# A change to a kernel

A Trainium2 kernel in raw Bass. Each change is traced through the code before it is run; then its result is given, and at the end why.

## The inputs

From the reference program:

~~~python
D_MODEL = 1024
BATCH = 1
SEQ = 512
DEPTH = 1
CHUNK = 64
HEAD_DIM = 64
D_MIX = D_MODEL
LRU_WIDTH = D_MIX // 2
LRU_BLOCKS = LRU_WIDTH // HEAD_DIM
LRU_BLOCK_DIM = LRU_WIDTH // LRU_BLOCKS
CONV_WIDTH = 4
LRU_C = 8.0
SWA_HEADS = D_MIX // 4 // HEAD_DIM
SWA_KV_HEADS = max(SWA_HEADS // 2, 1)
SWA_GROUP = SWA_HEADS // SWA_KV_HEADS
SWA_WIDTH = SWA_HEADS * HEAD_DIM
WINDOW = 128
SWA_NW = WINDOW // CHUNK
SB_HEADS = D_MIX // 4 // HEAD_DIM
SB_WIDTH = SB_HEADS * HEAD_DIM
SB_BLOCK = 128
SPLIT_SIZES = (LRU_WIDTH, LRU_WIDTH, SWA_WIDTH, SWA_KV_HEADS * HEAD_DIM, SWA_KV_HEADS * HEAD_DIM, SB_WIDTH, SB_WIDTH, SB_WIDTH)
PROJ_WIDTH = sum(SPLIT_SIZES)
NUM_BUCKETS = 32
MAX_DISTANCE = 128
N_EXPERTS = 32
TOP_K = 4
D_EXPERT = D_MODEL
SWIGLU_ALPHA = 1.702
SWIGLU_LIMIT = 7.0
MOE_BLOCK = 256
DN_ALPHA = (2 * DEPTH) ** 0.25
DN_BETA = (8 * DEPTH) ** -0.25
LN_EPS = 1e-5
RMS_EPS = 1e-6
kernel_name = 'hybrid_lru_swa_stickbreak_moe_deepnorm'
def setup_inputs(seed: int = 0) -> dict:
    key = jax.random.key(seed)
    k = jax.random.split(key, 32)
    L, D = DEPTH, D_MODEL
    def nrm(i, shape, scale):
        return scale * jax.random.normal(k[i], shape, jnp.float32)
    u = jax.random.uniform(k[31], (L, LRU_WIDTH), jnp.float32, 0.9, 0.999)
    a0 = u ** (1.0 / LRU_C)
    lru_lambda = jnp.log(a0) - jnp.log1p(-a0)
    return {
        'x': nrm(0, (BATCH, SEQ, D), 1.0),
        'ln_in_g': 1.0 + nrm(1, (D,), 0.02),
        'ln_in_b': nrm(2, (D,), 0.02),
        'rel_bias': nrm(3, (NUM_BUCKETS, SWA_HEADS), 0.5),
        'w_in': nrm(4, (L, D, PROJ_WIDTH), D ** -0.5),
        'b_in': nrm(5, (L, PROJ_WIDTH), 0.01),
        'conv_w': nrm(6, (L, CONV_WIDTH, LRU_WIDTH), CONV_WIDTH ** -0.5),
        'conv_b': nrm(7, (L, LRU_WIDTH), 0.01),
        'w_rg_a': nrm(8, (L, LRU_BLOCKS, LRU_BLOCK_DIM, LRU_BLOCK_DIM), LRU_BLOCK_DIM ** -0.5),
        'b_rg_a': nrm(9, (L, LRU_WIDTH), 0.01),
        'w_rg_x': nrm(10, (L, LRU_BLOCKS, LRU_BLOCK_DIM, LRU_BLOCK_DIM), LRU_BLOCK_DIM ** -0.5),
        'b_rg_x': nrm(11, (L, LRU_WIDTH), 0.01),
        'lru_lambda': lru_lambda,
        'sinks': nrm(12, (L, SWA_HEADS), 0.5),
        'grp_gain': 1.0 + nrm(13, (L, D_MIX), 0.02),
        'w_out': nrm(14, (L, D_MIX, D), DN_BETA * D_MIX ** -0.5),
        'b_out': nrm(15, (L, D), 0.01),
        'ln1_g': 1.0 + nrm(16, (L, D), 0.02),
        'ln1_b': nrm(17, (L, D), 0.02),
        'w_router': nrm(18, (L, D, N_EXPERTS), D ** -0.5),
        'b_router': nrm(19, (L, N_EXPERTS), 0.01),
        'w_exp_in': nrm(20, (L, N_EXPERTS, D, 2 * D_EXPERT), D ** -0.5),
        'b_exp_in': nrm(21, (L, N_EXPERTS, 2 * D_EXPERT), 0.01),
        'w_exp_out': nrm(22, (L, N_EXPERTS, D_EXPERT, D), DN_BETA * D_EXPERT ** -0.5),
        'b_exp_out': nrm(23, (L, N_EXPERTS, D), 0.01),
        'ln2_g': 1.0 + nrm(24, (L, D), 0.02),
        'ln2_b': nrm(25, (L, D), 0.02),
    }
def setup_inputs(seed=0):
    import zlib
    import numpy as np
    out = dict(_drawn_inputs(seed))
    spreads = {}
    factors = {'b_rg_a': 24.066,
     'b_rg_x': 8.0,
     'sinks': 7.746,
     'grp_gain': 3.163,
     'b_out': 3.976,
     'b_router': 3.049,
     'b_exp_in': 8.0,
     'b_exp_out': 8.0,
     'ln2_g': 8.094,
     'ln2_b': 7.99}
    for name, (base, spread) in spreads.items():
        noise = np.random.default_rng([zlib.crc32(name.encode()), seed]).standard_normal(out[name].shape)
        drawn = base * np.exp(spread * noise) if base else spread * noise
        out[name] = jnp.asarray(drawn.astype(out[name].dtype))
    for name, factor in factors.items():
        out[name] = (out[name] * factor).astype(out[name].dtype)
    return out
~~~

## The kernel

This version passes the check below. Parts that the changes do not touch are left out, as marked.

~~~python
import math
from contextlib import ExitStack
import concourse.bass as bass
import numpy as np
from concourse import mybir
F32 = mybir.dt.float32
F32R = mybir.dt.float32r
BF16 = mybir.dt.bfloat16
I32 = mybir.dt.int32
ALU = mybir.AluOpType
ACT = mybir.ActivationFunctionType
AX = mybir.AxisListType
P = 128
SEQ = 512
D = 1024
NT = SEQ // P
KD = D // P
LRU_TILES = 4
CHUNK = 64
NCH = SEQ // CHUNK
BKT = 32
NREL = 192
E = 32
TOPK = 4
F = 1024
SLOTS = 128
ALPHA_DN = 2.0 ** 0.25
LN_EPS = 1e-5
RMS_EPS = 1e-6
SW_ALPHA = 1.702
SW_LIMIT = 7.0
NEG = -1e30
MORE_PER_EXPERT = SEQ // SLOTS - 1
def most_over():
    best = 0
    for k in range(1, MORE_PER_EXPERT + 1):
        n = min(E, SEQ * TOPK // (SLOTS * k + 1))
        left = min(SEQ * TOPK - n * (SLOTS * k + 1), SEQ) if n < E else 0
        best = max(best, n * k + max(left - 1, 0) // SLOTS)
    return best
OVER = most_over()
RAW = 12
PARTS = 4
CW = 2048
MIX_CHUNKS = 13
IN_CHUNKS = KD
OUT_CHUNKS = KD // 2
EXP_CHUNKS = IN_CHUNKS + OUT_CHUNKS
PICK_AT = 2
PICKED = 9
SLOTS_AT = 9
BEHIND = 3
AHEAD = min(PARTS - 1, OUT_CHUNKS)
WIN_ORDER = [0, 1, 6, 7, 8, 4, 5, 2, 3]
IN_JOBS = [("x0", "x1"), ("x2", "x3"), ("bq0", "bq1"), ("bk0", "bk1"), ("bv0", "bv1"), ("sq0", "sq1"),
           ("sk", "sv"), ("g0", "g1"), ("g2", "g3")]
MIX_RAW = 4
C_ID = 0
C_TRI = C_ID + P
C_STRICT = C_TRI + P
C_ONES = C_STRICT + P
C_IOTA = C_ONES + P
C_REL = C_IOTA + P
C_EIOTA = C_REL + NREL
C_TOK = C_EIOTA + E
C_DUMP = C_TOK + NT * PICKED
C_NEG_DUMP = C_DUMP + 1
C_EPS = C_NEG_DUMP + 1
NCONST = C_EPS + 1
V_BIN = 0
V_CONVW = 18
V_CONVB = V_CONVW + 16
V_BA = V_CONVB + 4
V_BX = V_BA + 4
V_LAM = V_BX + 4
V_GAIN = V_LAM + 4
V_SINK = V_GAIN + 8
V_LNG = V_SINK + 2
V_LNB = V_LNG + KD
NVEC = V_LNB + KD
KEYS = [512, 384, 256, 128]
KOFF = [0, 512, 896, 1152]
KALL = 1280
def t5_buckets():
    rel = np.arange(NREL) - (P - 1)
    nb = BKT // 2
    exact = nb // 2
    n = np.abs(rel)
    nf = np.maximum(n, 1).astype(np.float32)
    large = exact + (
        np.log(nf / np.float32(exact)) / np.float32(math.log(P / exact)) * np.float32(nb - exact)
    ).astype(np.int32)
    large = np.minimum(large, nb - 1)
    return np.where(rel > 0, nb, 0) + np.where(n < exact, n, large)
def is_first(v):
    return isinstance(v, int) and v == 0
# ... lines 97 to 113 left out
GROUPS = [(512, (0, 1, 2, 3)), (256, (4, 5)), (256, (6, 7))]
def jobs(*names):
    return [("job", name) for name in names]
STEPS = (jobs("x0") + [("rel", 0)] + jobs("x1", "x2", "x3", "bq0", "r0", "r1", "r2", "r3", "bq1")
# ... lines 118 to 124 left out
JOBS = [name for what, name in STEPS if what == "job"]
JOB = {name: n for n, name in enumerate(JOBS)}
DONE_WITH = [max(JOB[name] for name in names) + 1 for names in IN_JOBS]
def hybrid_layer(nc, t, out):
    ctx = ExitStack()
    with ctx:
        def sem(name):
            return ctx.enter_context(nc.semaphore(name))
        def sb(name, shape, dt=F32, where=ctx):
            return where.enter_context(nc.sbuf_tensor(name, shape, dt))
        def dram(name, shape, dt=F32):
            return nc.dram_tensor(name, shape, dt, kind="Internal").ap()
# ... lines 137 to 140 left out
        psum = ctx.enter_context(nc.psum_tensor("banks", [P, 8, 512], F32))
# ... lines 142 to 153 left out
        def mb(name, shape, dt=F32):
            return sb(name, shape, dt, mix)
# ... lines 156 to 201 left out
        def in_slots(*shape):
            nonlocal used
            n = int(np.prod(shape))
            part = spare[:, used:used + n]
            used += n
            assert used <= spare.shape[1]
            if len(shape) == 2:
                return part.rearrange("p (a b) -> p a b", a=shape[0])
            return part.rearrange("p (a b c) -> p a b c", a=shape[0], b=shape[1])
# ... lines 211 to 264 left out
        def wide(v):
            return bass.AP(tensor=v.tensor, offset=v.offset, ap=[[0, P], [1, D]])
        w_in, w_out = t["w_in"], t["w_out"]
        def mixer_chunk(g):
            if g < 9:
                src, c = w_in, WIN_ORDER[g]
            else:
                src, c = w_out, g - 9
            return src[:, 256 * c:256 * c + 256].rearrange("(k p) n -> p k n", p=P)
        def stream(turn, c0):
            return c0 + EXP_CHUNKS * turn
        def raw_full(turn, c0):
            return 16 * (c0 // RAW + 1) + 16 * (EXP_CHUNKS // RAW) * turn
        def mixer_raw(g):
            return raw[:, g % MIX_RAW, :].rearrange("p (k n) -> p k n", k=KD)
        with mix, nc.Block() as block:
# ... lines 281 to 290 left out
                def ahead(q):
                    e, c = divmod(q, IN_CHUNKS)
                    sp.dma_start(raw[:, q, :], t["w_exp_in"][e, P * c:P * c + P, :]).then_inc(raw_in[q], 16)
# ... lines 294 to 317 left out
            def _(act):
# ... lines 319 to 333 left out
                for k in range(KD):
                    act.wait_ge(hT_ready, k + 1)
                    act.activation(hT[:, k, :], psum[:, k, :], ACT.Identity, scale=vec[:, V_LNG + k:V_LNG + k + 1],
                                   bias=vec[:, V_LNB + k:V_LNB + k + 1]).then_inc(hT_copied, 1)
                act.wait_ge(small_ready, 1)
                act.activation(sp_b[:, :], sp_a[:, :], ACT.Exp, scale=-1.0).then_inc(sp_exp, 1)
                act.wait_ge(zeroed, 1)
                def job(name):
# ... lines 342 to 393 left out
                    else:
                        dst = (t_a if c % 2 == 0 else t_x)[:, c // 2, :]
                        last = act.activation(dst, bank, ACT.Tanh, scale=0.5, bias=half_b[:, c:c + 1])
                    last.then_inc(job_copied, 1)
                def load_biases(h):
                    for m in range(3):
                        act.dma_start(bsrc[E * m:E * m + E, :], t["b_exp_in"][:, F * h:F * h + F]).then_inc(bsrc_in, 16)
                for what, n in STEPS:
# ... lines 402 to 412 left out
                    elif what == "z":
# ... lines 414 to 423 left out
                        act.drain()
                        act.activation(lg, lg, ACT.Ln, bias=1.0).then_inc(z_logs, 1)
                    elif what == "s":
                        act.wait_ge(sums_used, n + 1)
# ... lines 428 to 431 left out
                    elif what == "lru" and n == 0:
# ... lines 433 to 437 left out
                        for c in range(LRU_TILES):
# ... lines 439 to 442 left out
                            act.activation(conv_in[:, c, 0:SEQ], t_a[:, c, :], ACT.Tanh, scale=pos_hs[:, c:c + 1],
                                           bias=pos_hs[:, c:c + 1])
                            act.drain()
                            act.activation(t_a[:, c, :], t_a[:, c, :], ACT.Exp, scale=neg_hs[:, c:c + 1],
                                           bias=neg_hs[:, c:c + 1]).then_inc(lru_exp, 1)
                    elif what == "lru" and n == 1:
                        for c in range(LRU_TILES):
# ... lines 450 to 452 left out
                    elif what == "window":
                        act.wait_ge(win_max, 1)
                        for m in range(16):
                            act.activation(prob[:, m, :], prob[:, m, :], ACT.Exp, bias=nmx[:, m:m + 1],
                                           accum_out=psums[:, m:m + 1])
                        for j in range(2):
                            last = act.activation(esink[:, 8 * j:8 * j + 8], nmx[:, 8 * j:8 * j + 8], ACT.Exp,
                                                  bias=vec[:, V_SINK + j:V_SINK + j + 1])
                        last.then_inc(win_exp, 1)
                        load_biases(0)
# ... lines 463 to 484 left out
            def _(pool):
# ... lines 486 to 501 left out
                def split_biases(h):
# ... lines 503 to 505 left out
                    for m in range(1, 3):
                        for k in range(m, 3):
                            rows = slice(E * k, E * k + E)
                            pool.drain()
                            pool.tensor_tensor(bsrc[rows, :], bsrc[rows, :], parts[rows, :], ALU.subtract)
# ... lines 511 to 531 left out
            def _(dve):
                def normalise(i):
                    dve.wait_ge(std_ready, i + 1)
                    dve.reciprocal(rstd[:, i:i + 1], rstd[:, i:i + 1])
                    dve.drain()
                    dve.tensor_scalar(x[:, i, :], x[:, i, :], mv[:, i, 0:1], rstd[:, i:i + 1], ALU.subtract,
                                      ALU.mult).then_inc(xn_ready, 1)
# ... lines 539 to 552 left out
                dve.drain()
                dve.tensor_tensor(sp_a[:, :], sp_b[:, :], lam, ALU.max).then_inc(small_ready, 1)
                dve.tensor_scalar(sp_d[:, :], lam, -1.0, 0.0, ALU.mult, ALU.max)
                dve.tensor_scalar(q8[:, 0:2], vec[:, V_BIN + 8:V_BIN + 10], 0.125, None, ALU.mult)
                dve.tensor_scalar(q8[:, 2:4], vec[:, V_BIN + 12:V_BIN + 14], 0.125, None, ALU.mult)
# ... lines 558 to 581 left out
                def group_norm(g):
                    dve.wait_ge(job_copied, JOB[f"q{g}"] + 1)
                    dve.reciprocal(rms[g], rms[g])
                    dve.drain()
                    for c in GROUPS[g][1]:
                        dve.scalar_tensor_tensor(y[:, c, :], y[:, c, :], vec[:, V_GAIN + c:V_GAIN + c + 1],
                                                 rms[g], ALU.mult, ALU.mult).then_inc(yn_ready, 1)
                for what, n in STEPS:
                    if what == "z":
                        dve.wait_ge(z_logs, n + 1)
                        dve.scalar_tensor_tensor(lg, z, 0.0, lg, ALU.max, ALU.add)
                        dve.drain()
                        for b in range(NT):
# ... lines 595 to 621 left out
                    elif what == "window":
# ... lines 623 to 632 left out
                        dve.drain()
                        dve.tensor_reduce(mx[:, :], prob[:, :, :], AX.X, ALU.max)
                        dve.drain()
                        for j in range(2):
                            last = dve.tensor_scalar(nmx[:, 8 * j:8 * j + 8], mx[:, 8 * j:8 * j + 8],
                                                     vec[:, V_SINK + j:V_SINK + j + 1], -1.0, ALU.max, ALU.mult)
                        last.then_inc(win_max, 1)
                        dve.wait_ge(win_exp, 1)
# ... lines 641 to 699 left out
                for k in range(TOPK):
                    dve.tensor_reduce(top[:, :, k], left[:, :, :], AX.X, ALU.max)
                    dve.drain()
                    dve.tensor_tensor(cand[:, :, :], left[:, :, :], top[:, :, k:k + 1].broadcast_to([P, NT, E]),
# ... lines 704 to 706 left out
                    dve.drain()
                    dve.tensor_reduce(best[:, :], cand[:, :, :], AX.X, ALU.max)
                    dve.drain()
                    dve.tensor_tensor(pick[:, k, :, :], cand[:, :, :], best[:, :].unsqueeze(2).broadcast_to([P, NT, E]),
# ... lines 711 to 715 left out
                dve.tensor_copy(hot_b[:, :, :], hot[:, :, :]).then_inc(hot_ready, 1)
                dve.tensor_tensor(gsum[:, :], top[:, :, 0], top[:, :, 0], ALU.max)
                dve.drain()
                dve.tensor_tensor(top[:, :, :], top[:, :, :], gsum[:, :].unsqueeze(2).broadcast_to([P, NT, TOPK]),
# ... lines 720 to 750 left out
            def _(pe):
# ... lines 752 to 821 left out
                def logits(h):
                    pe.wait_ge(job_copied, JOB["bk1"] + 1)
                    if h:
                        pe.wait_ge(sums_used, h)
                    else:
                        pe.wait_ge(rel_copied, 1)
                    for b in range(NT):
                        o = psum[:, 4 + min(b, 2), (256 if b == 3 else 0):(256 if b == 3 else 0) + KEYS[b]]
                        last = pe.matmul(o, sbk[:, h // 2, P * b:P * b + P], sbq[:, h, P * b:SEQ], start=True, stop=True)
                    last.then_inc(z_ready, 1)
                def suffix_sums(h):
                    pe.wait_ge(sp_ready, h + 1)
                    for j in range(NT):
                        base = 256 if j == 3 else 0
                        for b in range(j, NT):
                            o = psum[:, 4 + min(j, 2), base + P * (b - j):base + P * (b - j) + KEYS[b]]
                            last = pe.matmul(o, tri if b == j else ones, lg[:, KOFF[b]:KOFF[b] + KEYS[b]],
                                             start=(b == j), stop=(b == NT - 1))
                    last.then_inc(sums_ready, 1)
                def values(h):
                    pe.wait_ge(w_ready, h + 1)
                    pe.wait_ge(job_copied, JOB["bv1"] + 1)
                    if h == 2:
                        pe.wait_ge(av_copied, 1)
                    for b in range(NT):
                        last = pe.matmul(psum[:, 7, P * b:SEQ], vpad[:, b, h, :], z[:, KOFF[b]:KOFF[b] + KEYS[b]],
                                         start=(h % 2 == 0 and b == 0), stop=(h % 2 == 1 and b == NT - 1))
                    if h % 2:
                        last.then_inc(av_ready, 1)
# ... lines 851 to 879 left out
                def turn_h1(i):
                    pe.wait_ge(h1_ready, i + 1)
                    if i:
                        pe.wait_ge(h1T_copied, i)
                    for k in range(KD):
                        last = pe.transpose(psum[:, 4 + k // 4, P * (k % 4):P * (k % 4) + P], x[:, i, P * k:P * k + P], ident)
                    last.then_inc(h1T_ready, 1)
                def route(i):
                    pe.wait_ge(h1T_copied, i + 1)
                    pe.wait_ge(rt_in, 32)
                    o = psum[:, 6, E * i:E * i + E]
                    for k in range(KD):
                        pe.matmul(o, h1T[:, k, P * i:P * i + P], w_rt[:, k, :], start=(k == 0), stop=False)
                    last = pe.matmul(o, ones[0:1, :], b_rt[:, :], start=False, stop=True)
                    if i == NT - 1:
                        last.then_inc(rt_ready, 1)
# ... lines 896 to 917 left out
        def eb(name, shape, dt=F32):
            return sb(name, shape, dt, ex)
# ... lines 920 to 926 left out
        glu_lin = eb("glu_lin", [P, 2 * F])
        glu, lin = glu_lin[:, 0:F], glu_lin[:, F:2 * F]
        ye = eb("ye", [P, D])
        sig = ye
# ... lines 931 to 933 left out
        rank_e = eb("rank_e", [P, NT])
        bias_in = eb("bias_in", [P, 512], BF16)
        one_row = eb("one_row", [P, SLOTS], BF16)
        gateT = eb("gateT", [P, P])
        b_out = eb("b_out", [P, D])
        slot_f = eb("slot_f", [P, 4])
        src_row = eb("src_row", [P, 1], I32)
        dst_row = eb("dst_row", [P, BEHIND + 1], I32)
        slot = eb("slot", [P, BEHIND + 1, 2])
        moving = eb("moving", [P, BEHIND, 2])
        extra = eb("extra", [P, E])
        reach = eb("reach", [P, E])
        e_one = eb("e_one", [P, E])
        ov_hot, ov_tmp = (v[:, 0:OVER * E].rearrange("p (n e) -> p n e", e=E) for v in (glu, lin))
        ov_e = eb("ov_e", [P, OVER])
        ov_base = eb("ov_base", [P, OVER + 1])
        ov_int = eb("ov_int", [P, OVER + 1], I32)
        slots_picked, sel_ready = sem("slots_picked"), sem("sel_ready")
        slots_ready, gathered = sem("slots_ready"), sem("gathered")
        bias_in_ready, one_ready = sem("bias_in_ready"), sem("one_ready")
        b_out_in, gateT_ready, gateT_copied = sem("b_out_in"), sem("gateT_ready"), sem("gateT_copied")
        offer_ready, offer_copied, offer_out = sem("offer_ready"), sem("offer_copied"), sem("offer_out")
        hi_done, chunk_used = sem("hi_done"), sem("chunk_used")
        xT_ready, x_hi_done, x_lo_done = sem("xT_ready"), sem("x_hi_done"), sem("x_lo_done")
        hidden_ready, glu_ready, sig_ready, act_ready = (
            sem("hidden_ready"), sem("glu_ready"), sem("sig_ready"), sem("act_ready"))
        aT_ready, a_hi_done, a_lo_done = sem("aT_ready"), sem("a_hi_done"), sem("a_lo_done")
        lin_ready = sem("lin_ready")
        y_scaled, scattered = sem("y_scaled"), sem("scattered")
        over_ready, pool_steps = sem("over_ready"), sem("pool_steps")
        offer = [glu, lin, ye[:, :], ye[:, :]]
        MAIN = EXP_CHUNKS * E
        def begins(e):
            return IN_CHUNKS + EXP_CHUNKS * (e - 1)
        with ex, nc.Block() as block:
            @block.sync
            def _(sp):
                def load(src, turn, c0):
                    s = c0 % RAW
                    dst = raw[:, s, :]
                    if len(src.shape) == 3:
                        dst = dst.rearrange("p (k n) -> p k n", k=2)
                    sp.wait_ge(lo_done, stream(turn, c0) - (RAW - 1))
                    sp.dma_start(dst, src).then_inc(raw_in[s], 16)
                def first_matrix(e, c):
                    return t["w_exp_in"][e, P * c:P * c + P, :]
                def second_matrix(e, c):
                    return t["w_exp_out"][e, 2 * P * c:2 * P * c + 2 * P, :].rearrange("(k p) n -> p k n", p=P)
                def rows(w, e, r0, n):
                    return w[bass.ds(e, 1), r0:r0 + n, :].rearrange("a r n -> (a r) n")
                def bias(v, e):
                    if not is_first(v):
                        sp.wait_ge(hidden_ready, v)
                    for n in range(4):
                        src = bias_dram[bass.ds(e, 1), n, :, :].rearrange("a m c -> (a m) c")
                        sp.dma_start(bias_in[32 * n:32 * n + 3, :], src).then_inc(bias_in_ready, 16)
                bias(0, 0)
                for i in range(NT):
                    sp.dma_start(b_out[E * i:E * i + E, :], t["b_exp_out"]).then_inc(b_out_in, 16)
                half = RAW - IN_CHUNKS
                with sp.Fori(1, E - 1) as i:
                    for c in range(half, IN_CHUNKS):
                        load(rows(t["w_exp_in"], i, P * c, P), i - 1, begins(1) + c)
                    for c in range(OUT_CHUNKS):
                        src = rows(t["w_exp_out"], i - 1, 2 * P * c, 2 * P).rearrange("(k p) n -> p k n", p=P)
                        load(src, i - 1, begins(1) + IN_CHUNKS + c)
                    for c in range(half):
                        load(rows(t["w_exp_in"], i + 1, P * c, P), i - 1, begins(2) + c)
                    bias(i, i)
                for c in range(half, IN_CHUNKS):
                    load(first_matrix(E - 1, c), 0, begins(E - 1) + c)
                bias(E - 1, E - 1)
                for e in (E - 2, E - 1):
                    for c in range(OUT_CHUNKS):
# ... lines 1008 to 1011 left out
                with sp.If(more > 0):
                    with sp.Fori(0, OVER) as n:
                        e = sp.value_load(ov_int[0:1, bass.ds(n, 1)], min_val=0, max_val=E - 1)
                        bias(E + n, e)
                        for c in range(EXP_CHUNKS):
                            if c < IN_CHUNKS:
# ... lines 1018 to 1025 left out
            def _(act):
                def part(turn, c0):
                    act.wait_ge(raw_in[c0 % RAW], raw_full(turn, c0))
                    if c0 >= PARTS:
                        act.wait_ge(chunk_used, stream(turn, c0) - (PARTS - 1))
                    act.activation(hi[:, c0 % PARTS, :], raw[:, c0 % RAW, :], ACT.Copy).then_inc(hi_done, 1)
                def x_part(v):
                    act.wait_ge(xT_ready, v + 1)
                    act.activation(x_hi[:, :, :], psum[:, 6:8, :].rearrange("p a (b s) -> p (a b) s", s=SLOTS),
                                   ACT.Copy).then_inc(x_hi_done, 1)
                def a_part(v):
                    act.wait_ge(aT_ready, v + 1)
                    act.activation(a_hi[:, :, :], psum[:, 6:8, :].rearrange("p a (b s) -> p (a b) s", s=SLOTS),
                                   ACT.Copy).then_inc(a_hi_done, 1)
                def sigmoid(v, out):
                    act.wait_ge(glu_ready, v + 1)
                    if not is_first(out):
                        act.wait_ge(scattered, 16 * out)
                    act.activation(sig[:, :], glu[:, :], ACT.Sigmoid, scale=SW_ALPHA).then_inc(sig_ready, 1)
                def scale_y(v, turn, c0, col, used):
                    act.wait_ge(chunk_used, stream(turn, c0) + OUT_CHUNKS)
                    if not is_first(v):
                        act.wait_ge(scattered, 16 * v)
                    act.wait_ge(act_ready, used)
                    act.activation(ye[:, :].rearrange("p (a n) -> p a n", a=2), psum[:, 4:6, :], ACT.Copy,
                                   scale=slot[:, col, 1:2]).then_inc(y_scaled, 1)
# ... lines 1052 to 1067 left out
                def step(i, last=False):
                    for c in range(AHEAD, IN_CHUNKS + AHEAD):
                        if c == PARTS + 2 and isinstance(i, int) and i == 1:
                            a_part(0)
                        part(i - 1, begins(1) + c)
                    for c in range(IN_CHUNKS + AHEAD, EXP_CHUNKS + AHEAD):
                        part(i - 1, begins(1) + c)
                        if c == IN_CHUNKS + AHEAD:
                            sigmoid(i, i - 1)
                            x_part(i + 1)
                    scale_y(i - 1, i - 1, begins(1) + IN_CHUNKS, BEHIND - 1 if last else BEHIND, i + 1)
                    a_part(i)
# ... lines 1080 to 1100 left out
            def _(pool):
                def held():
                    pool.sem_inc(pool_steps, 1)
                def pick(v, e, base=None):
                    if v is not None:
                        pool.wait_ge(slots_picked, v)
                        held()
                    pool.tensor_copy(rank_e[:, :], rank[:, :, bass.ds(e, 1)].rearrange("p i a -> p (i a)"))
                    pool.drain()
                    if base is not None:
                        pool.tensor_tensor(rank_e[:, :], rank_e[:, :], base, ALU.subtract)
                        pool.drain()
                    for i in range(NT):
                        pool.tensor_scalar(sel[:, i, :], cst[:, C_IOTA:C_IOTA + SLOTS], rank_e[:, i:i + 1], None,
                                           ALU.is_equal)
                    pool.drain()
                    pool.tensor_copy(tok[:, :, 6:9], gate_parts[:, :, :, bass.ds(e, 1)].rearrange("p i m a -> p i (m a)"))\
                        .then_inc(sel_ready, 1)
                def gather(v):
                    pool.wait_ge(slots_ready, v + 1)
                    if not is_first(v):
                        pool.wait_ge(xT_ready, v)
                        held()
                    pool.indirect_dma_start(xg[:, :], None, h1_dram,
                                            bass.IndirectOffsetOnAxis(ap=src_row[:, 0:1], axis=0)).then_inc(gathered, 16)
                def swiglu(v):
                    pool.wait_ge(lin_ready, v + 1)
                    pool.wait_ge(sig_ready, v + 1)
                    held()
                    pool.tensor_tensor(lin, lin, sig[:, :], ALU.mult).then_inc(act_ready, 1)
                def scatter(v, col):
                    pool.wait_ge(y_scaled, v + 1)
                    if is_first(v):
                        pool.wait_ge(offer_out, 16 * NT)
                    else:
                        pool.wait_ge(scattered, 16 * v)
                    held()
                    pool.indirect_dma_start(acc_dram, bass.IndirectOffsetOnAxis(ap=dst_row[:, col:col + 1], axis=0),
                                            ye[:, :], None, compute_op=ALU.add).then_inc(scattered, 16)
                pool.wait_ge(h1_out, 16 * NT)
                pool.wait_ge(acc_out, 16 * (NT + 1))
                pool.tensor_copy(tok[:, :, :], cst[:, C_TOK:C_TOK + NT * PICKED].rearrange("p (i c) -> p i c", i=NT))
                pool.drain()
                pick(None, 0)
                gather(0)
                pool.memset(one_row[:, :], 1.0).then_inc(one_ready, 1)
                pick(1, 1)
                gather(1)
                pick(2, 2)
                for i in range(NT):
                    pool.wait_ge(offer_copied, 2 * i + 2)
                    pool.dma_start(acc_dram[P * i:P * i + P, :], offer[i], accum_op=ALU.add).then_inc(offer_out, 16)
                pick(3, 3)
                swiglu(0)
                gather(2)
                def step(i, pick_next=True, gather_next=True):
                    if pick_next:
                        pick(i + 3, i + 3)
                    swiglu(i)
                    if gather_next:
                        gather(i + 2)
                    scatter(i - 1, BEHIND if gather_next else BEHIND - 1)
# ... lines 1163 to 1170 left out
                with pool.If(more > 0):
                    with pool.Fori(0, OVER) as n:
# ... lines 1173 to 1176 left out
                        gather(E + 1 + n)
                        swiglu(E + n)
                        scatter(E + n, 0)
                    pool.nop()
            @block.vector
            def _(dve):
                def part(turn, c0):
                    dve.wait_ge(hi_done, stream(turn, c0) + 1)
                    if c0 >= PARTS:
                        dve.wait_ge(chunk_used, stream(turn, c0) - (PARTS - 1))
                    dve.tensor_tensor(lo[:, c0 % PARTS, :], raw[:, c0 % RAW, :], hi[:, c0 % PARTS, :].bitcast(F32),
                                      ALU.subtract).then_inc(lo_done, 1)
                def slots(v):
                    dve.wait_ge(slots_picked, v + 1)
                    if not is_first(v):
                        dve.wait_ge(gathered, 16 * v)
                    if not isinstance(v, int) or v > BEHIND:
                        dve.wait_ge(scattered, 16 * (v - BEHIND))
                    dve.tensor_reduce(got[:, :], psum[:, 4, 0:PICKED].rearrange("p (a b) -> p a b", b=3), AX.X, ALU.add)
                    dve.tensor_copy(moving[:, :, :], slot[:, 0:BEHIND, :])
                    dve.drain()
                    dve.tensor_copy(src_row[:, :], got[:, 0:1])
                    dve.tensor_scalar(slot_f[:, 0:1], got[:, 1:2], cst[:, C_NEG_DUMP:C_NEG_DUMP + 1],
                                      cst[:, C_DUMP:C_DUMP + 1], ALU.mult, ALU.add)
                    dve.drain()
                    dve.tensor_copy(slot[:, 1:BEHIND + 1, :], moving[:, :, :])
                    dve.tensor_tensor(slot[:, 0, 0:1], slot_f[:, 0:1], got[:, 0:1], ALU.add)
                    dve.tensor_copy(slot[:, 0, 1:2], got[:, 2:3])
                    dve.drain()
                    dve.tensor_copy(dst_row[:, :], slot[:, :, 0]).then_inc(slots_ready, 1)
                def x_part(v):
                    dve.wait_ge(x_hi_done, v + 1)
                    dve.tensor_tensor(x_lo[:, :, :], psum[:, 6:8, :].rearrange("p a (b s) -> p (a b) s", s=SLOTS),
                                      x_hi[:, :, :].bitcast(F32), ALU.subtract).then_inc(x_lo_done, 1)
                def a_part(v):
                    dve.wait_ge(a_hi_done, v + 1)
                    dve.tensor_tensor(a_lo[:, :, :], psum[:, 6:8, :].rearrange("p a (b s) -> p (a b) s", s=SLOTS),
                                      a_hi[:, :, :].bitcast(F32), ALU.subtract).then_inc(a_lo_done, 1)
                def clip(v):
                    dve.wait_ge(hidden_ready, v + 1)
                    if is_first(v):
                        dve.wait_ge(offer_out, 16 * NT)
                    dve.tensor_scalar(glu.rearrange("p (a n) -> p a n", a=2), psum[:, 0:2, :], SW_LIMIT, None,
                                      ALU.min).then_inc(glu_ready, 1)
                    dve.tensor_scalar(lin.rearrange("p (a n) -> p a n", a=2), psum[:, 2:4, :], SW_LIMIT, -SW_LIMIT,
                                      ALU.min, ALU.max)
                def swiglu(v):
                    dve.drain()
                    dve.scalar_tensor_tensor(lin, lin, 1.0, glu, ALU.add, ALU.mult).then_inc(lin_ready, 1)
                def over_list():
                    dve.tensor_scalar(extra[:, :], count[:, :], float(SLOTS), None, ALU.is_gt)
                    for k in range(2, MORE_PER_EXPERT + 1):
                        dve.drain()
                        dve.scalar_tensor_tensor(extra[:, :], count[:, :], float(SLOTS * k), extra[:, :], ALU.is_gt,
                                                 ALU.add)
                    dve.memset(e_one[:, :], 1.0)
                    dve.drain()
                    dve.tensor_tensor_scan(reach[:, :], e_one[:, :], extra[:, :], 0.0, ALU.mult, ALU.add)
                    dve.drain()
                    n_at = cst[:, C_IOTA:C_IOTA + OVER].unsqueeze(2).broadcast_to([P, OVER, E])
                    to = reach[:, :].unsqueeze(1).broadcast_to([P, OVER, E])
                    dve.tensor_copy(ov_int[:, OVER:OVER + 1], reach[:, E - 1:E])
                    dve.tensor_tensor(ov_hot[:, :, :], to, n_at, ALU.is_gt)
                    dve.tensor_tensor(extra[:, :], reach[:, :], extra[:, :], ALU.subtract)
                    dve.drain()
                    begin = extra[:, :].unsqueeze(1).broadcast_to([P, OVER, E])
                    dve.tensor_tensor(ov_tmp[:, :, :], begin, n_at, ALU.is_le)
                    dve.drain()
                    dve.tensor_tensor(ov_hot[:, :, :], ov_hot[:, :, :], ov_tmp[:, :, :], ALU.mult)
                    dve.drain()
                    e_down = cst[:, C_EIOTA:C_EIOTA + E].unsqueeze(1).broadcast_to([P, OVER, E])
                    dve.tensor_tensor(ov_tmp[:, :, :], ov_hot[:, :, :], e_down, ALU.mult)
                    dve.drain()
                    dve.tensor_reduce(ov_e[:, :], ov_tmp[:, :, :], AX.X, ALU.add)
                    dve.tensor_reduce(ov_base[:, 0:OVER], ov_hot[:, :, :], AX.X, ALU.add)
                    dve.drain()
                    dve.scalar_tensor_tensor(ov_int[:, 0:OVER], ov_base[:, 0:OVER], float(E), ov_e[:, :], ALU.mult,
                                             ALU.subtract)
                    dve.tensor_tensor(ov_tmp[:, :, :], n_at, begin, ALU.subtract)
                    dve.drain()
                    dve.tensor_scalar(ov_tmp[:, :, :], ov_tmp[:, :, :], 1.0, float(SLOTS), ALU.add, ALU.mult)
                    dve.tensor_scalar(ov_e[:, :], ov_base[:, 0:OVER], -2.0 * SEQ, 2.0 * SEQ, ALU.mult, ALU.add)
                    dve.drain()
                    dve.tensor_tensor(ov_tmp[:, :, :], ov_tmp[:, :, :], ov_hot[:, :, :], ALU.mult)
                    dve.drain()
                    dve.tensor_reduce(ov_base[:, 0:OVER], ov_tmp[:, :, :], AX.X, ALU.add)
                    dve.drain()
                    dve.tensor_tensor(ov_base[:, 0:OVER], ov_base[:, 0:OVER], ov_e[:, :], ALU.add)
                    dve.drain()
                    dve.memset(ov_base[:, OVER:OVER + 1], 0.0).then_inc(over_ready, 1)
                dve.memset(dst_row[:, :], 0)
                dve.memset(slot[:, :, :], 0.0)
                dve.drain()
                for q in range(IN_CHUNKS + AHEAD):
                    if q == 2:
                        slots(0)
                    if q == PARTS:
                        x_part(0)
                        slots(1)
                    if q == PARTS + 2:
                        slots(2)
                    if q == IN_CHUNKS:
                        clip(0)
                        swiglu(0)
                        x_part(1)
                    part(0, q)
                def step(i, last=False):
                    for c in range(AHEAD, IN_CHUNKS + AHEAD):
                        if c == PARTS + 2 and isinstance(i, int) and i == 1:
                            a_part(0)
                        if c == SLOTS_AT and not last:
                            slots(i + 2)
                        part(i - 1, begins(1) + c)
                    clip(i)
                    for c in range(IN_CHUNKS + AHEAD, EXP_CHUNKS + AHEAD):
                        part(i - 1, begins(1) + c)
                        if c == IN_CHUNKS + AHEAD:
                            swiglu(i)
                            x_part(i + 1)
                    a_part(i)
                step(1)
                with dve.Fori(2, E - 1) as i:
                    step(i)
                step(E - 1, last=True)
                for c in range(AHEAD, OUT_CHUNKS):
                    part(0, begins(E) + c)
                over_list()
                dve.wait_ge(over_ready, 1)
                more = dve.value_load(ov_int[0:1, OVER:OVER + 1], min_val=0, max_val=OVER)
                with dve.If(more > 0):
                    with dve.Fori(0, OVER) as n:
                        dve.wait_ge(scattered, 16 * (E + n))
                        slots(E + 1 + n)
                        x_part(E + 1 + n)
                        for c in range(IN_CHUNKS):
                            part(n, MAIN + c)
                        clip(E + n)
                        swiglu(E + n)
                        a_part(E + n)
                        for c in range(IN_CHUNKS, EXP_CHUNKS):
                            part(n, MAIN + c)
                    dve.nop()
            @block.tensor
            def _(pe):
                def pick(v):
                    pe.wait_ge(sel_ready, v + 1)
                    if not is_first(v):
                        pe.wait_ge(slots_ready, v)
                    for i in range(NT):
                        last = pe.matmul(psum[:, 4, 0:PICKED], sel[:, i, :], tok[:, i, :], start=(i == 0), stop=(i == NT - 1))
                    last.then_inc(slots_picked, 1)
                def turn_x(v):
                    pe.wait_ge(gathered, 16 * (v + 1))
                    for k in range(KD):
                        last = pe.transpose(psum[:, 6 + k // 4, P * (k % 4):P * (k % 4) + P], xg[:, P * k:P * k + P], ident)
                    last.then_inc(xT_ready, 1)
                def turn_act(v):
                    pe.wait_ge(act_ready, v + 1)
                    for k in range(KD):
                        last = pe.transpose(psum[:, 6 + k // 4, P * (k % 4):P * (k % 4) + P], lin[:, P * k:P * k + P], ident)
                    last.then_inc(aT_ready, 1)
                def offers():
# ... lines 1339 to 1341 left out
                    for u in range(2 * NT):
# ... lines 1343 to 1345 left out
                        elif u:
                            pe.wait_ge(x_lo_done, 1)
                        r = slice(E * i, E * i + E)
                        pe.matmul(psum[:, 5 + u % 3, :], gateT[r, :], b_out[r, 512 * h:512 * h + 512], start=True,
                                  stop=True).then_inc(offer_ready, 1)
# ... lines 1351 to 1363 left out
                def first_product(v, turn, c0, pick_next=None, dummy=0):
# ... lines 1365 to 1367 left out
                    if not is_first(v):
                        pe.wait_ge(lin_ready, v)
                    for c in range(IN_CHUNKS):
                        if c == PICK_AT and is_first(v):
                            offers()
                        if c == PICK_AT and isinstance(v, int) and v == 1:
                            turn_act(0)
                        if c == PICK_AT and pick_next is not None:
                            if not (isinstance(v, int) and v < 2):
                                pe.wait_ge(y_scaled, v - 1)
                            pick(pick_next)
                        products(turn, c0 + c, 0, 4, 1, x_hi, x_lo, c, c == 0)
                    pe.wait_ge(bias_in_ready, 64 * (v + 1))
                    if is_first(v):
                        pe.wait_ge(one_ready, 1)
                    for n in range(4):
                        r = slice(32 * n, 32 * n + 3)
                        last = pe.matmul(psum[:, n, :], one_row[r, :], bias_in[r, :], start=False, stop=True)
                    last.then_inc(hidden_ready, 1)
                def second_product(v, turn, c0):
                    pe.wait_ge(a_hi_done, v + 1)
                    pe.wait_ge(a_lo_done, v + 1)
                    if not is_first(v):
                        pe.wait_ge(y_scaled, v)
                    for c in range(OUT_CHUNKS):
                        products(turn, c0 + c, 4, 2, 2, a_hi, a_lo, 2 * c, c == 0, c == OUT_CHUNKS - 1)
                pick(0)
                turn_x(0)
                pick(1)
# ... lines 1397 to 1399 left out
                def step(i, last=False):
                    first_product(i, i - 1, begins(1), pick_next=None if last else i + 2)
                    pe.wait_ge(a_lo_done, i)
                    turn_x(i + 1)
                    pe.wait_ge(slots_ready, i + 2 if last else i + 3)
                    second_product(i - 1, i - 1, begins(1) + IN_CHUNKS)
                    pe.wait_ge(x_lo_done, i + 2)
                    turn_act(i)
# ... lines 1408 to 1426 left out
        with ExitStack() as fin, nc.Block() as block:
# ... lines 1428 to 1439 left out
            def _(sp):
                for i in range(NT):
                    sp.dma_start(s[:, i, :], acc_dram[P * i:P * i + P, :]).then_inc(sum_in[i], 16)
                sp.dma_start(gain2[:, :], wide(t["ln2_g"])).then_inc(ln2_in, 16)
                sp.dma_start(shift2[:, :], wide(t["ln2_b"])).then_inc(ln2_in, 16)
                for i in range(NT):
                    sp.wait_ge(shifted_odd if i % 2 else shifted_even, i // 2 + 1)
                    sp.dma_start(out[P * i:P * i + P, :], s[:, i, :]).then_inc(out_done, 16)
                sp.wait_ge(out_done, 16 * NT)
            @block.scalar
            def _(act):
                for i in range(NT + 1):
                    if i < NT:
                        act.wait_ge(var2_ready, i + 1)
                        act.activation(rstd2[:, i:i + 1], rstd2[:, i:i + 1], ACT.Sqrt).then_inc(std2_ready, 1)
                    if i:
                        act.wait_ge(off_ready, i)
                        act.activation(s[:, i - 1, :], s[:, i - 1, :], ACT.Identity, scale=rstd2[:, i - 1:i],
                                       bias=off2[:, i - 1:i]).then_inc(normed, 1)
            @block.gpsimd
            def _(pool):
                pool.wait_ge(ln2_in, 32)
                for i in range(0, NT, 2):
                    pool.wait_ge(scaled2, i + 1)
                    pool.tensor_tensor(s[:, i, :], s[:, i, :], shift2[:, :], ALU.add).then_inc(shifted_even, 1)
            @block.vector
            def _(dve):
                def offset(i):
                    dve.wait_ge(std2_ready, i + 1)
                    dve.reciprocal(rstd2[:, i:i + 1], rstd2[:, i:i + 1])
                    dve.drain()
                    dve.tensor_scalar(off2[:, i:i + 1], mv2[:, i, 0:1], rstd2[:, i:i + 1], -1.0, ALU.mult,
                                      ALU.mult).then_inc(off_ready, 1)
                def scale(i):
                    dve.wait_ge(normed, i + 1)
                    dve.wait_ge(ln2_in, 32)
                    dve.tensor_tensor(s[:, i, :], s[:, i, :], gain2[:, :], ALU.mult).then_inc(scaled2, 1)
                    if i % 2:
                        dve.drain()
                        dve.tensor_tensor(s[:, i, :], s[:, i, :], shift2[:, :], ALU.add).then_inc(shifted_odd, 1)
# ... lines 1480 to 1494 left out
def kernel(**inputs):
    from concourse import bacc
    from concourse.bass_utils import run_bass_kernel_spmd
    nc = bacc.Bacc("TRN2", target_bir_lowering=False, num_devices=1)
    arrays = {f"in_{k}": np.ascontiguousarray(v) for k, v in laid_out(inputs).items()}
    t = {k[3:]: nc.dram_tensor(k, v.shape, F32, kind="ExternalInput").ap() for k, v in arrays.items()}
    out = nc.dram_tensor("out_0", [SEQ, D], F32, kind="ExternalOutput").ap()
    hybrid_layer(nc, t, out)
    r = run_bass_kernel_spmd(nc, [arrays], core_ids=[0])
    return r.results[0]["out_0"].reshape(1, SEQ, D)
def laid_out(inputs):
    a = {k: np.asarray(v) for k, v in inputs.items()}
    def cols(v):
        return np.asarray(v, np.float32).reshape(-1, P).T
# ... lines 1509 to 1513 left out
    for g, name in enumerate(("w_rg_a", "w_rg_x")):
        for n in range(8):
            r = slice(64 * (n % 2), 64 * (n % 2) + 64)
            w_rg[r, n // 2, g, r] = a[name][0, n]
    return {
# ... lines 1519 to 1532 left out
~~~

## The check

Each version is built for the chip and then run in the instruction-level simulator with its race detector on. The run must end, and the outputs must be finite and agree with the reference within bounds. A version can fail by a data race, a semaphore race, a deadlock, NaN or inf, wrong values, a read of memory that it has not written, or a refusal by the build. The simulator fills memory that was never written with NaN and refuses most reads of bytes that still belong to an earlier tile.

## Change 1, to the kernel above

~~~diff
--- before.py
+++ after.py
@@ -950,7 +950,7 @@
         ov_int = eb("ov_int", [P, OVER + 1], I32)
         slots_picked, sel_ready = sem("slots_picked"), sem("sel_ready")
         slots_ready, gathered = sem("slots_ready"), sem("gathered")
-        bias_in_ready, one_ready = sem("bias_in_ready"), sem("one_ready")
+        bias_in_ready, one_ready, plus_one_set = sem("bias_in_ready"), sem("one_ready"), sem("plus_one_set")
         b_out_in, gateT_ready, gateT_copied = sem("b_out_in"), sem("gateT_ready"), sem("gateT_copied")
         offer_ready, offer_copied, offer_out = sem("offer_ready"), sem("offer_copied"), sem("offer_out")
         hi_done, chunk_used = sem("hi_done"), sem("chunk_used")
@@ -987,9 +987,10 @@
                     for n in range(4):
                         src = bias_dram[bass.ds(e, 1), n, :, :].rearrange("a m c -> (a m) c")
                         sp.dma_start(bias_in[32 * n:32 * n + 3, :], src).then_inc(bias_in_ready, 16)
-                bias(0, 0)
                 for i in range(NT):
                     sp.dma_start(b_out[E * i:E * i + E, :], t["b_exp_out"]).then_inc(b_out_in, 16)
+                sp.wait_ge(plus_one_set, 1)
+                bias(0, 0)
                 half = RAW - IN_CHUNKS
                 with sp.Fori(1, E - 1) as i:
                     for c in range(half, IN_CHUNKS):
@@ -1125,6 +1126,9 @@
                                             bass.IndirectOffsetOnAxis(ap=src_row[:, 0:1], axis=0)).then_inc(gathered, 16)
                 def swiglu(v):
                     pool.wait_ge(lin_ready, v + 1)
+                    held()
+                    pool.tensor_tensor(lin, lin, glu, ALU.mult)
+                    pool.drain()
                     pool.wait_ge(sig_ready, v + 1)
                     held()
                     pool.tensor_tensor(lin, lin, sig[:, :], ALU.mult).then_inc(act_ready, 1)
@@ -1218,11 +1222,8 @@
                         dve.wait_ge(offer_out, 16 * NT)
                     dve.tensor_scalar(glu.rearrange("p (a n) -> p a n", a=2), psum[:, 0:2, :], SW_LIMIT, None,
                                       ALU.min).then_inc(glu_ready, 1)
-                    dve.tensor_scalar(lin.rearrange("p (a n) -> p a n", a=2), psum[:, 2:4, :], SW_LIMIT, -SW_LIMIT,
-                                      ALU.min, ALU.max)
-                def swiglu(v):
-                    dve.drain()
-                    dve.scalar_tensor_tensor(lin, lin, 1.0, glu, ALU.add, ALU.mult).then_inc(lin_ready, 1)
+                    dve.tensor_scalar(lin.rearrange("p (a n) -> p a n", a=2), psum[:, 2:4, :], 1.0 + SW_LIMIT,
+                                      1.0 - SW_LIMIT, ALU.min, ALU.max).then_inc(lin_ready, 1)
                 def over_list():
                     dve.tensor_scalar(extra[:, :], count[:, :], float(SLOTS), None, ALU.is_gt)
                     for k in range(2, MORE_PER_EXPERT + 1):
@@ -1264,6 +1265,8 @@
                     dve.tensor_tensor(ov_base[:, 0:OVER], ov_base[:, 0:OVER], ov_e[:, :], ALU.add)
                     dve.drain()
                     dve.memset(ov_base[:, OVER:OVER + 1], 0.0).then_inc(over_ready, 1)
+                dve.memset(bias_in[0:64, :], 0.0)
+                dve.memset(bias_in[64:P, :], 1.0).then_inc(plus_one_set, 1)
                 dve.memset(dst_row[:, :], 0)
                 dve.memset(slot[:, :, :], 0.0)
                 dve.drain()
@@ -1277,7 +1280,6 @@
                         slots(2)
                     if q == IN_CHUNKS:
                         clip(0)
-                        swiglu(0)
                         x_part(1)
                     part(0, q)
                 def step(i, last=False):
@@ -1291,7 +1293,6 @@
                     for c in range(IN_CHUNKS + AHEAD, EXP_CHUNKS + AHEAD):
                         part(i - 1, begins(1) + c)
                         if c == IN_CHUNKS + AHEAD:
-                            swiglu(i)
                             x_part(i + 1)
                     a_part(i)
                 step(1)
@@ -1311,7 +1312,6 @@
                         for c in range(IN_CHUNKS):
                             part(n, MAIN + c)
                         clip(E + n)
-                        swiglu(E + n)
                         a_part(E + n)
                         for c in range(IN_CHUNKS, EXP_CHUNKS):
                             part(n, MAIN + c)
@@ -1381,7 +1381,7 @@
                     if is_first(v):
                         pe.wait_ge(one_ready, 1)
                     for n in range(4):
-                        r = slice(32 * n, 32 * n + 3)
+                        r = slice(32 * n, 32 * n + 4)
                         last = pe.matmul(psum[:, n, :], one_row[r, :], bias_in[r, :], start=False, stop=True)
                     last.then_inc(hidden_ready, 1)
                 def second_product(v, turn, c0):
~~~

### Trace

1. Hunks in order.
- New semaphore `plus_one_set`; no SBUF growth.
- SP: `bias(0, 0)` moves below the `b_out` loads and behind `sp.wait_ge(plus_one_set, 1)`.
- Pool `swiglu`: an added in-place `lin * glu` with a drain, between the `lin_ready` and `sig_ready` waits.
- DVE `clip`: the limits on `lin` become 8 and -6, and `lin_ready` moves to that instruction; DVE `swiglu` and its drain are removed, with three calls.
- DVE start: `bias_in[0:64]` set to 0 and `bias_in[64:P]` to 1.
- PE: the bias matmul takes four rows per quadrant, into banks 0 to 3.

2. Arithmetic. Does the +1 reach the right banks, once? For n = 0..3, `r = slice(32 * n, 32 * n + 4)` gives rows 0-3, 32-35, 64-67, 96-99. The bias DMA writes `bias_in[32 * n:32 * n + 3, :]`, so rows 3, 35, 67 and 99 keep their memset values: 0, 0, 1, 1. `one_row` is set whole by `pool.memset(one_row[:, :], 1.0)`. Banks 0 and 1 gain 0, banks 2 and 3 gain 1. `clip` reads `psum[:, 0:2, :]` for `glu` and `psum[:, 2:4, :]` for `lin`. Clipping u+1 to [1-7, 1+7] equals clip(u)+1. Pool then forms (lin+1)·glu, then times sig: the old value, apart from fp32 rounding. The overflow turns use the same rows, since only rows 32n to 32n+2 are ever reloaded.

3. Who writes row 32n+3 before PE reads it? DVE's two memsets come first on its queue, and the second increments `plus_one_set`. SP waits for 1, then issues four DMAs, each adding 16 to `bias_in_ready`. PE waits for `64 * (v + 1)`: 64 at v = 0. So memset, SP, DMA and PE form a chain. The first memset has no increment; is it covered? The Trainium skill gives VectorE a strict FIFO queue in which a later op starts only once the pipe has emptied. The printed `for j in range(2): last = dve.tensor_scalar(nmx...` with one `last.then_inc(win_max, 1)` hands both halves to ACT in the same manner. The first memset is therefore finished when the second signals.

4. Can the whole-tile memset strike a leftover of the earlier block? `bias_in` lies in the `ex` space, and `pool.wait_ge(h1_out, 16 * NT)` waits for DMAs of the earlier block. Where their sources lie is left out. Before the change, SP wrote rows of all four quadrants over the same columns at the block's start without a wait, and DVE wiped neighbouring `slot` and `dst_row` over all partitions. A 128-row source at those columns would already have collided. The remaining candidate is a source confined to untouched rows, and no printed line shows one. Stores feeding `bias_dram` must already have ended, since `bias(0, 0)` read it with no wait here. Nothing printed supports a fault.

5. Does the SP wait hang? DVE's memsets wait on nothing. The `b_out` loads come earlier now and need nothing from `bias(0, 0)`. SP then proceeds to its Fori; `load` still waits on `lo_done`, which DVE's `part` supplies. No cycle. `bias(1, 1)` waits for `hidden_ready` 1, after PE has read all sixteen rows at v = 0, so the fourth row brings no new reuse hazard.

6. Pool reads `glu` behind `lin_ready` alone; is `glu` complete? `clip` issues the `glu` write, then the `lin` write carrying `lin_ready`. The removed drain used to separate them from the increment. By the FIFO rule of step 3, the first clip has finished when the second completes. The two clips touch disjoint columns, so neither reads the other's result. The pool side has `lin_ready >= v + 1` at v = 0, v = 1 and v = 31; one increment per turn, 32 for the main turns, then one per overflow turn, as before.

7. Pool's own pair: the first `tensor_tensor` writes `lin`, the second reads it. `pool.drain()` stands between, then the `sig_ready` wait and `held()`. Both operands are SBUF fp32 [128, 1024], legal for GpSimd; PSUM is not touched. `sig` is `ye`, and only the second multiply reads it, after `sig_ready`. Sharing `glu` with ACT's sigmoid is read against read. `held()` merely adds 1 to `pool_steps`, which no printed wait uses.

8. WAR on `glu`, the riskiest point: its reader moved from DVE to another engine. What stops `clip(v + 1)` from overwriting `glu` while Pool multiplies?
- v = 0: `clip(1)` waits for `hidden_ready` 2. PE raises that at the end of `first_product(1)`, which ran `turn_act(0)` at c = 2, and that waits for `act_ready` 1. Pool raises `act_ready` only on the second multiply, after the drain.
- v = 1: `step(1)` on PE ends in `turn_act(1)`, waiting for `act_ready` 2; `first_product(2)` and `hidden_ready` 3 follow.
- v = 31: `over_list` writes `glu` and `lin` as `ov_hot` and `ov_tmp`. DVE has passed `a_part(31)`, which waits for `a_hi_done` 32, itself behind `aT_ready` 32 and so `act_ready` 32.
- Overflow: PE's loop is left out; DVE's printed `a_part(E + n)` precedes the next `clip` and needs the same chain through `act_ready`.
Pool's write to `lin` has the same guards, and PE's transposes read `lin` only after `act_ready`.

9. PSUM reuse: `first_product(v)` waits for `lin_ready, v`, which now fires directly on the second clip. Banks 2 and 3 are read by that very instruction, banks 0 and 1 by the earlier one in FIFO order. PE can start sooner, but only after both reads. ACT reads banks 4 to 7 in the printed lines, so the earlier start adds no collision on banks 0 to 3.

10. Removed drains. After `clip`, the next DVE work is `part` on `raw`, `hi` and `lo`, and `x_part` behind `x_hi_done`; neither consumes `glu` or `lin`. `over_list` comes much later and drains between its own dependent ops. At v = 0 `clip` still waits for `offer_out, 16 * NT` before touching `glu` and `lin`, which served as offer buffers. DVE issues less than before, so ACT, waiting on `glu_ready`, and Pool, waiting on `lin_ready`, are not held back; Pool's new multiply needs no signal beyond these.

11. Weighing. No certain fault was found. The new access that carries most risk is Pool's read of `glu`; it is closed behind by `lin_ready` in DVE order, and ahead by `pe.wait_ge(act_ready, v + 1)` in `turn_act`, before the next `hidden_ready`. The values agree through the constant row. Residual doubt lies with the left-out placement of earlier buffers and the overflow loop on PE. The forecast is a pass.

Verdict before the run: it passes the check (chance of passing: 88 in 100).

### Result

The version passed the check. It also gave the right result on a Trainium2 chip.

## Why change 1 passed

A near version failed with a data race:

~~~text
RaceCondition: Serialization hazard (Pool instruction with Q7 core 4 writing SBUF partitions 64-79 then Pool instruction with Q7 core 0 writing SBUF partitions 64-79): the earlier instruction is Pool instruction #65 and engine Pool is only synchronized with Pool instructions through #63 when the current instruction issues; two Q7 cores both reading, or both writing, the same 16 SBUF partitions at the same time can corrupt data and hang the Pool engine (seen on trn2 hardware). Make the Pool engine wait for the earlier instruction's completion before it issues the current one.
Earlier instruction:
[cut]
~~~

From that version to this one:

~~~diff
--- before.py
+++ after.py
@@ -951,5 +951,5 @@
         slots_picked, sel_ready = sem("slots_picked"), sem("sel_ready")
         slots_ready, gathered = sem("slots_ready"), sem("gathered")
-        bias_in_ready, one_ready = sem("bias_in_ready"), sem("one_ready")
+        bias_in_ready, one_ready, plus_one_set = sem("bias_in_ready"), sem("one_ready"), sem("plus_one_set")
         b_out_in, gateT_ready, gateT_copied = sem("b_out_in"), sem("gateT_ready"), sem("gateT_copied")
         offer_ready, offer_copied, offer_out = sem("offer_ready"), sem("offer_copied"), sem("offer_out")
@@ -990,5 +990,5 @@
                 for i in range(NT):
                     sp.dma_start(b_out[E * i:E * i + E, :], t["b_exp_out"]).then_inc(b_out_in, 16)
-                sp.wait_ge(one_ready, 1)
+                sp.wait_ge(plus_one_set, 1)
                 bias(0, 0)
                 half = RAW - IN_CHUNKS
@@ -1148,9 +1148,5 @@
                 pick(None, 0)
                 gather(0)
-                pool.memset(one_row[:, :], 1.0)
-                pool.memset(bias_in[0:64, :], 0.0)
-                pool.memset(bias_in[64:P, :], 1.0)
-                pool.drain()
-                pool.sem_inc(one_ready, 1)
+                pool.memset(one_row[:, :], 1.0).then_inc(one_ready, 1)
                 pick(1, 1)
                 gather(1)
@@ -1270,4 +1266,6 @@
                     dve.drain()
                     dve.memset(ov_base[:, OVER:OVER + 1], 0.0).then_inc(over_ready, 1)
+                dve.memset(bias_in[0:64, :], 0.0)
+                dve.memset(bias_in[64:P, :], 1.0).then_inc(plus_one_set, 1)
                 dve.memset(dst_row[:, :], 0)
                 dve.memset(slot[:, :, :], 0.0)
~~~

The easiest place to break is the constant row: `bias_in` rows 32n+3 need a value before PE's four-row matmul, and the fill starts at partitions 0 and 64. In this version DVE does it: `dve.memset(bias_in[64:P, :], 1.0).then_inc(plus_one_set, 1)`. SP waits for it, then its bias DMAs give PE `64 * (v + 1)`. DVE's second memset starts in another quadrant than the first, so by the Trainium skill's VectorE page it is held until the first finishes.

The near version put the fills on Pool, after `pool.memset(one_row[:, :], 1.0)`, with one `pool.drain()` behind all three. Cores are counted from the operand's start partition: core 4 of the 128-partition `one_row` memset covers 64-79, and core 0 of `bias_in[64:P]` covers the same partitions. That is the message's core pair; the instructions are likely these two, as the message is cut. It says Pool was synchronized only through #63 while #65 was the earlier write. The deciding rule is the message's: two Q7 cores both reading, or both writing, the same 16 partitions need the earlier instruction's completion first, by a wait or an explicit drain. The hazard is real on trn2. Moving the fills to DVE leaves Pool with the start-0 memset there.

The trace in hindsight. Steps 3 and 8 decided it: the `plus_one_set` chain, and `act_ready` guarding `glu`.

Step 3 is false in "a later op starts only once the pipe has emptied": the VectorE page says an op that is not held starts earlier. The two memsets are ordered all the same, since starts 0 and 64 lie in quadrants 0 and 2. Step 6 leans on that rule for two start-0 clips, which are not held; what is left there is DVE's strict FIFO, and the pass agrees with it in the simulator and on the chip. Step 10 leaves out the overflow turns, where `a_part(E + n)` follows `clip(E + n)`; it reads neither `glu` nor `lin`, so the step's conclusion stands.

Steps 4 and 8 rest partly on left-out lines; the pass settles the earlier-buffer doubt for the simulator. No step asked which Q7 cores Pool's operands map to, the near version's fault.

To carry over. When a partition-sliced fill is placed on Pool, count Q7 cores from each operand's start partition and check that no unwaited neighbouring Pool instruction reaches the same 16 partitions through another core. When the fill is on another engine, follow its semaphore to the first reader.
